# A change to a kernel

A Trainium2 kernel in raw Bass. Each change is traced through the code before it is run; then its result is given, and at the end why.

## The inputs

From the reference program:

~~~python
D_MODEL = 1024
BATCH = 1
SEQ = 1024
DEPTH = 1
DEC_BATCH = 8
DEC_SEQ = 16
PAST_LEN = 256
CHUNK = 64
ROPE_THETA = 10000.0
NORM_EPS = 1e-6
DA_HEADS = 4
DA_HEAD_DIM = 64
DA_V_DIM = 2 * DA_HEAD_DIM
DA_Q_BLOCK = 128
SW_HEADS = 8
SW_KV_HEADS = 2
SW_GROUP = SW_HEADS // SW_KV_HEADS
SW_HEAD_DIM = 64
WINDOW = 128
WINDOW_CHUNKS = WINDOW // CHUNK
MEM_TOKENS = 256
MEM_HEADS = 4
MEM_HEAD_DIM = 128
MEM_WIDTH = MEM_HEADS * MEM_HEAD_DIM
PEER_HEADS = 8
PEER_N_KEYS = 128
PEER_N_EXPERTS = PEER_N_KEYS * PEER_N_KEYS
PEER_KEY_DIM = 128
PEER_TOPK = 16
PEER_BLOCK = 256
DA_Q_COLS = DA_HEADS * 2 * DA_HEAD_DIM
DA_K_COLS = DA_HEADS * 2 * DA_HEAD_DIM
DA_V_COLS = DA_HEADS * DA_V_DIM
SW_Q_COLS = SW_HEADS * SW_HEAD_DIM
SW_KV_COLS = SW_KV_HEADS * SW_HEAD_DIM
GATE_COLS = 2 * D_MODEL
IN_COLS = DA_Q_COLS + DA_K_COLS + DA_V_COLS + SW_Q_COLS + 2 * SW_KV_COLS + GATE_COLS
kernel_name = "hybrid_diffattn_swa_peer_stream_step"
~~~

The reference program's inputs, by name, type and shape:

~~~text
x_prompt: float32 [1, 1024, 1024]
mem_prompt: float32 [1, 256, 1024]
x_sample: float32 [8, 16, 1024]
cache_diff_k: float32 [1, 8, 256, 4, 2, 64]
cache_diff_v: float32 [1, 8, 256, 4, 128]
cache_swa_k: float32 [1, 8, 128, 2, 64]
cache_swa_v: float32 [1, 8, 128, 2, 64]
cache_mem_k: float32 [1, 8, 256, 4, 128]
cache_mem_v: float32 [1, 8, 256, 4, 128]
norm_mix_g: float32 [1, 1024]
w_in: float32 [1, 1024, 4352]
lambda_q1: float32 [1, 64]
lambda_k1: float32 [1, 64]
lambda_q2: float32 [1, 64]
lambda_k2: float32 [1, 64]
diff_subln_g: float32 [1, 128]
swa_sinks: float32 [1, 8]
w_branch_a: float32 [1, 512, 1024]
w_branch_b: float32 [1, 512, 1024]
w_out: float32 [1, 1024, 1024]
norm_mem_g: float32 [1, 1024]
norm_memkv_g: float32 [1, 1024]
w_mem_q: float32 [1, 1024, 512]
w_mem_k: float32 [1, 1024, 512]
w_mem_v: float32 [1, 1024, 512]
w_mem_o: float32 [1, 512, 1024]
norm_ffn_g: float32 [1, 1024]
w_peer_q: float32 [1, 1024, 1024]
peer_keys1: float32 [1, 8, 128, 64]
peer_keys2: float32 [1, 8, 128, 64]
peer_u: float32 [1, 16384, 1024]
peer_v: float32 [1, 16384, 1024]
final_norm_g: float32 [1024]
~~~

## The kernel

This version passes the check below. Parts that the changes do not touch are left out, as marked.

~~~python
from contextlib import ExitStack
import numpy as np
import concourse.bass as bass
from concourse import mybir
F32 = mybir.dt.float32
F32R = mybir.dt.float32r
BF16 = mybir.dt.bfloat16
U32 = mybir.dt.uint32
ALU = mybir.AluOpType
ACT = mybir.ActivationFunctionType
AXX = mybir.AxisListType.X
P = 128
D = 1024
KD = D // P
TP = 1024
NB, TS = 8, 16
NT = 9
N = NT * P
EPS = 1e-6
CW = 512
ROPED, PLAIN = 3, 5
def along(ap, n):
    return ap.unsqueeze(2).to_broadcast([ap.shape[0], ap.shape[1], n])
def over(ap, n):
    return ap.unsqueeze(1).to_broadcast([ap.shape[0], n, ap.shape[1]])
def open_phase(nc, ctx, name):
    def sb(label, shape, dt=F32):
        return ctx.enter_context(nc.sbuf_tensor(f"{name}_{label}", shape, dt))
# ... lines 29 to 55 stand in the diff
        zs_out = [sem(f"zs_out{n}") for n in range(3)]
        t_ready = sem("t_ready")
        zt_ready = sem("zt_ready")
        zt_out = [sem(f"zt_out{n}") for n in range(3)]
        sk_out, copies = sem("sk_out"), sem("copies")
        H, ident = K["H"], K["ident"]
# ... lines 62 to 102 stand in the diff
                for n in range(3):
                    sp.wait_ge(zs_out[n], 16 * (3 * (ROPED + PLAIN + 1) + 1))
            @block.gpsimd
            def _(pool):
                pool.dma_start(S["swa_k_sample"][:, 0:P - TS, :], I["cache_swa_k"][:, TS:P, :]).then_inc(copies, 16)
                pool.dma_start(S["swa_v_sample"][:, 0:P - TS, :], I["cache_swa_v"][:, TS:P, :]).then_inc(copies, 16)
                pool.wait_ge(copies, 32)
            @block.scalar
            def _(act):
                act.sem_inc(zt_ready, 3)
# ... lines 113 to 124 stand in the diff
                    act.activation(zt[:, t % 3, :], tp[t % 3][:, :], ACT.Copy).then_inc(zt_ready, 1)
# ... lines 126 to 139 stand in the diff
                    act.wait_ge(zt_out[t % 3], 16 * (c * 3 + 1) + 64 * (t // 3))
                    act.activation(zt[:, t % 3, 0:P], tp[t % 3][:, 0:P], ACT.Copy).then_inc(zt_ready, 1)
                    act.wait_ge(zt_ready, c * NT + t + 1 + 3)
                    for kv in range(2):
                        for half in range(2):
                            act.dma_start(S["skt"][2 * kv:2 * kv + 2, 64 * half:64 * half + 64, t * P:t * P + P]
                                          .rearrange("j p n -> p j n"),
                                          zt[64 * kv:64 * kv + 64, t % 3, 0:P].unsqueeze(1).to_broadcast([64, 2, P]))\
                               .then_inc(zt_out[t % 3], 16)
                for n in range(3):
                    act.wait_ge(zt_out[n], 16 * (ROPED * 3 + 1) + 64 * 3)
            @block.vector
# ... lines 152 to 158 stand in the diff
                def normed(t):
                    dve.wait_ge(rooted, t + 1)
                    dve.reciprocal(K["rstd"][:, t:t + 1], std[:, t:t + 1])
                    dve.drain()
# ... lines 163 to 196 stand in the diff
            @block.tensor
            def _(pe):
# ... lines 199 to 205 stand in the diff
                def turn(c, t, blocks):
                    if blocks == 1:
                        pe.wait_ge(small, t + 1 + 3)
                    else:
                        pe.wait_ge(roped, c * NT + t + 1 + 3)
                    pe.wait_ge(zt_ready, c * NT + t + 1)
                    for j in range(blocks):
                        last = pe.transpose(tp[t % 3][:, j * P:(j + 1) * P], zs[:, t % 3, j * P:(j + 1) * P], ident[:, :])
# ... lines 214 to 252 stand in the diff
NH = 4
PAST = 256
NKS = PAST + TS
HALF = 64
SCALE = HALF ** -0.5
FAR = -1e30
LAM0 = 0.8 - 0.6
def at(pair, x):
    return pair * 2 + x // NT, x // NT, x % NT
def phase_diff(nc, sem, K, I, S):
    with ExitStack() as ctx:
        sb, ps = open_phase(nc, ctx, "diff")
        q = [sb(f"q{s}", [P, N]) for s in range(2)]
        k = [sb(f"k{s}", [P, N]) for s in range(2)]
        v = [sb(f"v{s}", [P, NT, P]) for s in range(2)]
        ck = [sb(f"ck{s}", [P, NB, NKS]) for s in range(2)]
        cv = [sb(f"cv{s}", [P, 2 * NB, P]) for s in range(2)]
        nv = [sb(f"nv{s}", [TS, NB, P]) for s in range(2)]
# ... lines 271 to 286 left out
        junk = sb("junk", [P, P])
# ... lines 288 to 299 left out
        OA = K["OA"]
# ... lines 301 to 304 left out
        with nc.Block() as block:
            @block.sync
            def _(sp):
                def load(h, s):
                    col = h * P
                    for dst, src in (
                        (q[s][:, :], S["zt"][h, :, :]),
                        (k[s][:, :], S["zt"][4 + h, :, :]),
                        (ck[s][:, :, 0:PAST], I["cache_diff_kt"][h].rearrange("p (b n) -> p b n", b=NB)),
                        (v[s][:, :, :], S["z"][3 * N:4 * N, col:col + P].rearrange("(t p) e -> p t e", p=P)),
                        (cv[s][:, :, :], I["cache_diff_v"][:, col:col + P].rearrange("(b p) e -> p b e", p=P)),
                        (nv[s][:, :, :], S["z"][3 * N + TP:4 * N, col:col + P].rearrange("(b p) e -> p b e", p=TS)),
# ... lines 317 to 332 left out
            def _(act):
                act.sem_inc(p_ready, 2)
                act.sem_inc(t_copied, 2)
# ... lines 336 to 338 left out
                def exponents(h, s, i):
                    n, a = h * NT + i, (s * NT + i) % 2
                    width = (i + 1) * P if i < 8 else NKS
                    for m in range(2):
                        act.wait_ge(m_ready, 2 * n + m + 1)
                        act.activation(pr[a][m][:, 0:width], sp_[m][:, 0:width], ACT.Exp, scale=SCALE,
                                       bias=negm[:, a, m:m + 1], accum_out=den[:, a, m:m + 1]).then_inc(p_ready, 1)
                def copy_turned(h, s, i):
                    n, a = h * NT + i, (s * NT + i) % 2
                    first = sum(groups[:i])
                    act.wait_ge(o_ready, n + 1)
                    for c in range(groups[i]):
                        g = first + c
                        bank = tp[(s * NG + g) % 2]
                        act.wait_ge(t_ready, h * NG + g + 1)
                        if i < 8:
                            w = min(4, i + 1 - 4 * c) * P
                            act.activation(wt[a][:, c * 4 * P:c * 4 * P + w],
                                           bank[:, :, :].rearrange("p j n -> p (j n)")[:, 0:w], ACT.Copy)\
                               .then_inc(t_copied, 1)
                        else:
                            for j in range(3):
                                rows = P if j < 2 else TS
                                last = act.activation(diag(wpad[0:rows, j, :]),
                                                      bank[0:rows, j, :].rearrange("p (b n) -> p b n", b=NB), ACT.Copy)
                            last.then_inc(t_copied, 1)
                def squares(h, s, i):
                    act.wait_ge(o_done, h * NT + i + 1 + 2)
                    act.activation(junk[:, :], OA[:, i, bass.ds(h * P, P)], ACT.Square,
                                   accum_out=K["sso"][:, bass.ds(h + NH * i, 1)])
                    act.drain()
                with act.Fori(0, 2) as pair:
                    for x in range(2 * NT + 3):
                        if x < 2 * NT:
                            exponents(*at(pair, x))
                        if 1 <= x <= 2 * NT:
                            copy_turned(*at(pair, x - 1))
                        if x >= 3:
                            squares(*at(pair, x - 3))
            @block.vector
            def _(dve):
                dve.sem_inc(o_done, 2)
                dve.wait_ge(lam_in, 16)
                dve.tensor_tensor(lprod[:, :, :], lam[:, 0:2, :], lam[:, 2:4, :], ALU.mult)
                dve.drain()
                dve.tensor_reduce(lsum[:, :], lprod[:, :, :], AXX, ALU.add).then_inc(lam_sum, 1)
                dve.wait_ge(lam_exp, 1)
                dve.scalar_tensor_tensor(out=neglam[:, :], in0=lexp[:, 1:2], scalar=-LAM0, in1=lexp[:, 0:1],
                                         op0=ALU.add, op1=ALU.subtract)
                dve.wait_ge(constants, 5)
                def maxima(h, s, i):
                    n, a = h * NT + i, (s * NT + i) % 2
                    width = (i + 1) * P if i < 8 else NKS
                    for m in range(2):
                        dve.wait_ge(s_ready, 2 * n + m + 1)
                        dve.tensor_reduce(mx[:, a, m:m + 1], sp_[m][:, 0:width], AXX, ALU.max)
                        dve.drain()
                        dve.tensor_scalar(negm[:, a, m:m + 1], mx[:, a, m:m + 1], -SCALE, None, ALU.mult)\
                           .then_inc(m_ready, 1)
                def samples(pair, s):
                    dve.drain()
                    dve.wait_ge(loaded[s], (pair + 1) * 96)
                    dve.tensor_copy(diag(qpad[:, :]), q[s][:, TP:N].rearrange("p (b n) -> p b n", b=NB))
                    dve.tensor_copy(ck[s][:, :, PAST:NKS], k[s][:, TP:N].rearrange("p (b n) -> p b n", b=NB))\
                       .then_inc(samples_in, 1)
                def combine(h, s, i):
                    n, a, r = h * NT + i, (s * NT + i) % 2, (s * NT + i) % 3
                    width = (i + 1) * P if i < 8 else NKS
# ... lines 407 to 411 left out
                    dve.scalar_tensor_tensor(out=pr[a][0][:, 0:width], in0=pr[a][1][:, 0:width], scalar=ratio[:, a:a + 1],
                                             in1=pr[a][0][:, 0:width], op0=ALU.mult, op1=ALU.add).then_inc(w_ready, 1)
# ... lines 414 to 429 left out
            def _(pe):
                pe.sem_inc(o_ready, 2)
                def scores(h, s, i):
                    n = h * NT + i
                    for m in range(2):
# ... lines 435 to 444 left out
                        width = (i + 1) * P
# ... lines 446 to 451 left out
                def turn(h, s, i):
                    n, a = h * NT + i, (s * NT + i) % 2
                    first = sum(groups[:i])
                    pe.wait_ge(w_ready, n + 1)
                    for c in range(groups[i]):
                        g = first + c
                        pe.wait_ge(t_copied, h * NG + g + 1)
                        bank = tp[(s * NG + g) % 2]
                        blocks = 3 if i == NT - 1 else min(4, i + 1 - 4 * c)
                        for j in range(blocks):
                            at = (4 * c + j) * P
                            w = TS if i == NT - 1 and j == 2 else P
                            last = pe.transpose(bank[0:w, j, :], pr[a][0][:, at:at + w], K["ident"][:, :])
                        last.then_inc(t_ready, 1)
# ... lines 466 to 493 left out
NKW = P + TS
def phase_window(nc, sem, K, I, S):
    with ExitStack() as ctx:
        sb, ps = open_phase(nc, ctx, "win")
# ... lines 498 to 528 left out
        OB = K["OB"]
        def diag(ap):
            return ap[:, 0:NB * (P + TS)].rearrange("p (b n) -> p b n", b=NB)[:, :, 0:TS]
        with nc.Block() as block:
# ... lines 533 to 563 left out
            def _(act):
                act.sem_inc(p_ready, 2)
                act.sem_inc(t_copied, 2)
                act.wait_ge(constants, 7)
                def exponents(j, s, i):
                    n, a, d = j * NT + i, (s * NT + i) % 2, (s * NT + i) % 3
                    width = P if i == 0 else 2 * P if i < 8 else NKW
# ... lines 571 to 575 left out
                def copy_turned(j, s, i):
# ... lines 577 to 579 left out
                    if i < NT - 1:
                        w = 2 if i == 0 else 4
                        act.activation(wt[a][:, 0:w, :], tp[a][:, 0:w, :], ACT.Copy).then_inc(t_copied, 1)
# ... lines 583 to 595 left out
            def _(dve):
                dve.sem_inc(o_done, 2)
# ... lines 598 to 600 left out
                def maxima(j, s, i):
                    n, a = j * NT + i, (s * NT + i) % 2
                    width = P if i == 0 else 2 * P if i < 8 else NKW
# ... lines 604 to 617 left out
                def finish(j, s, i):
# ... lines 619 to 625 left out
                    dve.tensor_tensor(OB[:, i, bass.ds(j * P, P)].rearrange("p (r e) -> p r e", r=2), op[a][:, :, :],
                                      along(rden[:, a, :], HALF), ALU.mult).then_inc(o_done, 1)
# ... lines 628 to 636 left out
            def _(pe):
                pe.sem_inc(o_ready, 2)
                def scores(j, s, i):
# ... lines 640 to 643 left out
                    for r in range(2):
# ... lines 645 to 650 left out
                        first = max(i - 1, 0) * P
                        width = (i + 1) * P - first
# ... lines 653 to 658 left out
                def turn(j, s, i):
                    n, a = j * NT + i, (s * NT + i) % 2
                    pe.wait_ge(p_ready, n + 1 + 2)
                    pe.wait_ge(t_copied, n + 1)
                    x = 0
                    for r in range(2):
                        for c in range(1 if i == 0 else 2):
                            w = TS if i == NT - 1 and c == 1 else P
                            last = pe.transpose(tp[a][0:w, x, :], pr[a][:, r, c * P:c * P + w], K["ident"][:, :])
                            x += 1
                    last.then_inc(t_ready, 1)
# ... lines 670 to 699 left out
def phase_merge(nc, sem, K, I, S):
    with ExitStack() as ctx:
        sb, ps = open_phase(nc, ctx, "merge")
# ... lines 703 to 718 left out
        junk = sb("junk", [P, D])
        tp = [ps(f"t{a}", [P, 4, P]) for a in range(2)]
        ya, yb, yo = ps("ya", [P, D]), ps("yb", [P, D]), ps("yo", [P, D])
        w_in, gsub_in, gates_in = sem("merge_w_in"), sem("gsub_in"), sem("gates_in")
# ... lines 723 to 730 left out
        H, OA, OB = K["H"], K["OA"], K["OB"]
        with nc.Block() as block:
            @block.sync
            def _(sp):
                sp.dma_start(gsub[:, :], I["diff_subln_g"]).then_inc(gsub_in, 16)
                sp.dma_start(wa[:, :, :], I["w_branch_a"].rearrange("(k p) n -> p k n", p=P)).then_inc(w_in, 16)
                sp.dma_start(wb[:, :, :], I["w_branch_b"].rearrange("(k p) n -> p k n", p=P)).then_inc(w_in, 16)
                sp.dma_start(wo[:, :, :], I["w_out"].rearrange("(k p) n -> p k n", p=P)).then_inc(w_in, 16)
                zg = S["z"][4 * N:8 * N, :].rearrange("(c t p) n -> t p c n", c=4, p=P)
                sp.dma_start(gates[:, :, :], zg[0]).then_inc(gates_in, 16)
                with sp.Fori(1, NT) as t:
                    sp.wait_ge(m_ready, t)
                    sp.dma_start(gates[:, :, :], zg[bass.ds(t, 1)].rearrange("a p c n -> (a p) c n")).then_inc(gates_in, 16)
            @block.scalar
            def _(act):
                act.sem_inc(t_copied, 2)
                act.activation(std[:, :], K["sso"][:, :], ACT.Sqrt, scale=1.0 / P, bias=K["eps"][:, 0:1]).then_inc(rooted, 1)
                act.wait_ge(gsub_ready, 1)
                act.activation(obn[:, :], OB[:, 0, :], ACT.Copy).then_inc(obn_ready, 1)
                def copy_branches(t, first):
                    at = 0 if first else 4 * t - 2
                    if not first:
                        act.wait_ge(y_ready, t)
                    act.wait_ge(t_ready, at + 1)
                    act.activation(oat[:, :, :], tp[0][:, :, :], ACT.Copy, scale=gsub1[:, 0:1]).then_inc(t_copied, 1)
                    act.wait_ge(t_ready, at + 2)
                    act.activation(obt[:, :, :], tp[1][:, :, :], ACT.Copy).then_inc(t_copied, 1)
# ... lines 758 to 760 left out
                def copy_merged(t, last_tile=False):
                    at = 4 * t + (2 if last_tile else 4)
                    act.wait_ge(out_ready, t + 1)
                    for x in range(2):
                        act.wait_ge(t_ready, at + x + 1)
                        act.activation(mt[:, 4 * x:4 * x + 4, :], tp[x][:, :, :], ACT.Copy).then_inc(t_copied, 1)
                def squares(t):
                    act.wait_ge(h_added, t + 1 + 1)
                    act.activation(junk[:, :], tile_of(H, t), ACT.Square, accum_out=K["ss"][:, bass.ds(t, 1)])
                    act.drain()
                copy_branches(0, True)
                open_gates(0)
                act.activation(obn[:, :], OB[:, 1, :], ACT.Copy).then_inc(obn_ready, 1)
                with act.Fori(1, NT - 1) as t:
                    copy_branches(t, False)
                    open_gates(t)
                    act.activation(obn[:, :], tile_of(OB, t + 1), ACT.Copy).then_inc(obn_ready, 1)
# ... lines 778 to 787 left out
            def _(dve):
                dve.sem_inc(h_added, 1)
                dve.wait_ge(gsub_in, 16)
                dve.tensor_scalar(gsub1[:, :], gsub[:, :], 1.0 - LAM0, None, ALU.mult).then_inc(gsub_ready, 1)
# ... lines 792 to 794 left out
                def normed(t):
                    dve.tensor_tensor(oan[:, :].rearrange("p (h e) -> p h e", h=NH),
                                      tile_of(OA, t).rearrange("p (h e) -> p h e", h=NH),
                                      along(rso[:, bass.ds(t * NH, NH)], P), ALU.mult).then_inc(oan_ready, 1)
                def merged(t, first):
# ... lines 800 to 806 left out
                    dve.tensor_tensor(m[:, :], ma[:, :], mb[:, :], ALU.add).then_inc(m_ready, 1)
                def residual(t):
                    dve.wait_ge(out_ready, t + 1 + 1)
                    dve.tensor_tensor(tile_of(H, t), tile_of(H, t), yo[:, :], ALU.add).then_inc(h_added, 1)
# ... lines 811 to 823 left out
            def _(pe):
                pe.sem_inc(out_ready, 1)
                pe.wait_ge(w_in, 48)
                def branches(t, first):
                    at = 0 if first else 4 * t - 2
# ... lines 829 to 847 left out
                def output(t, last_tile=False):
                    at = 4 * t + (2 if last_tile else 4)
# ... lines 850 to 869 left out
def phase_memory(nc, sem, K, I, S):
    with ExitStack() as ctx:
        sb, ps = open_phase(nc, ctx, "mem")
# ... lines 873 to 886 left out
        xn = sb("xn", [P, D])
        xt = sb("xt", [P, KD, P])
# ... lines 889 to 897 left out
        junk = sb("junk", [P, D])
# ... lines 899 to 903 left out
        m_in, w_in, g_in, cache_in = sem("mem_in"), sem("mem_w_in"), sem("mem_g_in"), sem("mem_cache_in")
        squared, rooted, padded = sem("mem_squared"), sem("mem_rooted"), sem("mem_padded")
        x_ready = sem("mem_x_ready")
        x_turned, xt_ready = sem("mem_x_turned"), sem("mem_xt_ready")
# ... lines 908 to 914 left out
        H, ident = K["H"], K["ident"]
        def diag(ap):
            return ap[:, 0:NB * (P + TS)].rearrange("p (b n) -> p b n", b=NB)[:, :, 0:TS]
        with nc.Block() as block:
# ... lines 919 to 938 left out
            def _(act):
# ... lines 940 to 956 left out
                def exponents(t):
                    act.wait_ge(m_ready, t + 1)
                    for h in range(4):
                        last = act.activation(pr[:, h, :], sp_[:, h, :], ACT.Exp, scale=MSCALE, bias=negm[:, h:h + 1],
                                              accum_out=den[:, h:h + 1])
# ... lines 962 to 968 left out
                def squares(t):
                    act.wait_ge(h_added, t + 1)
                    act.activation(junk[:, :], tile_of(H, t), ACT.Square, accum_out=K["ss"][:, bass.ds(t, 1)])
                    act.drain()
# ... lines 973 to 994 left out
            def _(dve):
# ... lines 996 to 1007 left out
                def normed(t):
                    dve.tensor_scalar(xn[:, :], tile_of(H, t), K["rstd"][:, bass.ds(t, 1)], None, ALU.mult)\
                       .then_inc(x_ready, 1)
# ... lines 1011 to 1045 left out
            def _(pe):
                mnt = [xt, pt]
                def turn(n):
                    pe.wait_ge(x_ready, n + 1)
                    for k in range(KD):
                        last = pe.transpose(tp[:, k, :], xn[:, k * P:(k + 1) * P], ident[:, :])
                    last.then_inc(x_turned, 1)
# ... lines 1053 to 1155 left out
def phase_retrieve(nc, sem, K, I, S):
    with ExitStack() as ctx:
        sb, ps = open_phase(nc, ctx, "top")
# ... lines 1159 to 1164 left out
        xn = sb("xn", [P, D])
        qt = xn[:, :].rearrange("p (h n) -> p h n", h=PH)
        xt = sb("xt", [P, KD, P])
# ... lines 1168 to 1193 left out
        w_in, g_in, iotas = sem("top_w_in"), sem("top_g_in"), sem("top_iotas")
        rooted, rstd_ready = sem("top_rooted"), sem("top_rstd_ready")
        x_ready, x_turned, xt_ready = sem("top_x_ready"), sem("top_x_turned"), sem("top_xt_ready")
# ... lines 1197 to 1206 left out
        H, ident = K["H"], K["ident"]
        batches = P // OH
        with nc.Block() as block:
            @block.sync
            def _(sp):
                sp.dma_start(g[:, :], I["norm_ffn_g"]).then_inc(g_in, 16)
                sp.dma_start(wq[:, :, :], I["w_peer_q"].rearrange("(k p) n -> p k n", p=P)).then_inc(w_in, 16)
                sp.dma_start(keys[:, :, :], I["peer_keys"].rearrange("h p n -> p h n")).then_inc(w_in, 16)
                sp.sem_inc(x_stored, 16)
                def store_x(t):
                    sp.wait_ge(xt_ready, t + 1)
                    sp.dma_start(S["xt"][bass.ds(t, 1)].rearrange("a p k n -> (a p) k n"), xt[:, :, :]).then_inc(x_stored, 16)
# ... lines 1219 to 1230 left out
            def _(pool):
                pool.sem_inc(pool_scaled, 2)
# ... lines 1233 to 1249 left out
            def _(act):
                act.sem_inc(w_copied, 4)
                act.sem_inc(act_scaled, 2)
                act.sem_inc(w_stored, 16)
                act.activation(std[:, :], K["ss"][:, :], ACT.Sqrt, scale=1.0 / D, bias=K["eps"][:, 0:1]).then_inc(rooted, 1)
                act.wait_ge(g_in, 16)
                act.wait_ge(rstd_ready, 1)
                def scores(t, s):
                    act.activation(xn[:, :], tile_of(H, t), ACT.Copy, scale=K["rstd"][:, bass.ds(t, 1)]).then_inc(x_ready, 1)
                    act.wait_ge(x_turned, t + 1)
# ... lines 1260 to 1262 left out
                    last.then_inc(xt_ready, 1)
                    act.wait_ge(q_ready, t + 1)
                    act.activation(qt[:, :, :], qp[:, :, :], ACT.Copy).then_inc(q_copied, 1)
# ... lines 1266 to 1275 left out
                def copy(t, b, r):
                    for x in range(2):
                        act.wait_ge(w_made, 32 * t + 2 * b + x + 1 + 4)
                        act.activation(tile_w[:, :, bass.ds(b * OH + 4 * x, 4)].rearrange("p j n -> p n j"),
                                       kp[2 * r + x][:, :].rearrange("p (n j) -> p n j", n=4), ACT.Copy).then_inc(w_copied, 1)
                def spread(t):
# ... lines 1282 to 1286 left out
                    act.activation(gt[:, :], tp[:, 2, :], ACT.Copy).then_inc(turned_ready, 1)
# ... lines 1288 to 1303 left out
            def _(dve):
# ... lines 1305 to 1316 left out
                def choose(t, s):
# ... lines 1318 to 1359 left out
                    dve.tensor_tensor(picked[:, 2, :].rearrange("p (k h) -> p h k", h=PH), above[:, :, :],
                                      along(rmass[:, :], TOP), ALU.mult).then_inc(picked_ready, 1)
# ... lines 1362 to 1388 left out
            def _(pe):
                pe.sem_inc(w_made, 4)
                def scores(t, again=True):
# ... lines 1392 to 1394 left out
                    last.then_inc(x_turned, 1)
                    if not again:
                        pe.wait_ge(w_in, 32)
                    pe.wait_ge(xt_ready, t + 1)
# ... lines 1399 to 1437 left out
TC = N // NH3
NY = 2 * NT
def phase_experts(nc, sem, K, I, S):
    with ExitStack() as ctx:
        sb, ps = open_phase(nc, ctx, "exp")
        xh, xl = sb("xh", [P, KD, N], F32R), sb("xl", [P, KD, N], F32R)
# ... lines 1444 to 1457 left out
        xh_ready, xl_ready = sem("ex_xh_ready"), sem("ex_xl_ready")
        u_in = [sem("ex_u_in0"), sem("ex_u_in1")]
        v_in = [sem("ex_v_in0"), sem("ex_v_in1")]
        w_in = [sem("ex_w_in0"), sem("ex_w_in1")]
# ... lines 1462 to 1470 left out
        H = K["H"]
        with nc.Block() as block:
            @block.sync
            def _(sp):
                def load_u(e, s):
                    sp.dma_start(u[s][:, :, :].rearrange("p k n -> p (k n)"),
                                 I["peer_u"][bass.ds(e, 1)].rearrange("a p n -> (a p) n")).then_inc(u_in[s], 16)
# ... lines 1478 to 1480 left out
                def load_w(e, s):
                    sp.dma_start(w[s][:, :, :], S["w"][:, :, bass.ds(e, 1), :].rearrange("p t a n -> p t (a n)"))\
                      .then_inc(w_in[s], 16)
                load_u(0, 0)
                for t in range(NT):
                    if t >= 2:
                        sp.wait_ge(xl_ready, t - 1)
                    sp.dma_start(v[t % 2][:, :], S["xt"][t].rearrange("p k n -> p (k n)")).then_inc(x_in[t % 2], 16)
# ... lines 1489 to 1491 left out
                sp.wait_ge(xl_ready, NT)
# ... lines 1493 to 1504 left out
            def _(act):
                act.sem_inc(h_taken, NH3)
                act.sem_inc(ah_ready, NH3)
                def high_u(e, s, turn):
                    act.wait_ge(u_in[s], 16 * (turn + 1))
                    act.activation(uh[s][:, :, :], u[s][:, :, :], ACT.Copy).then_inc(uh_ready, 1)
                def step(e, s, turn, next_turn):
# ... lines 1512 to 1514 left out
                    act.wait_ge(v_in[s], 16 * (turn + 1))
                    act.wait_ge(y_ready, NY * (e + 1))
                    act.activation(vh[s][:, :], v[s][:, :], ACT.Copy).then_inc(vh_ready, 1)
# ... lines 1518 to 1521 left out
                    def high_a(c):
                        act.wait_ge(p_ready, NH3 * e + c + 1 + NH3)
                        act.activation(ah[s][:, c * TC:(c + 1) * TC], prod[:, c, :], ACT.Copy).then_inc(ah_ready, 1)
# ... lines 1525 to 1528 left out
                for t in range(NT):
                    act.wait_ge(x_in[t % 2], 16 * (t // 2 + 1))
                    act.activation(xh[:, :, t * P:(t + 1) * P], v[t % 2][:, :].rearrange("p (k n) -> p k n", k=KD), ACT.Copy).then_inc(xh_ready, 1)
                act.wait_ge(xl_ready, NT)
# ... lines 1533 to 1538 left out
            def _(dve):
                dve.sem_inc(p_ready, NH3)
                dve.sem_inc(y_added, 4)
                def low_u(e, s):
                    dve.wait_ge(uh_ready, e + 1)
                    dve.tensor_tensor(ul[s][:, :, :], u[s][:, :, :], uh[s][:, :, :], ALU.subtract).then_inc(ul_ready, 1)
                def step(e, s, turn, first=False, last=False):
# ... lines 1546 to 1549 left out
                    dve.tensor_tensor(vl[s][:, :], v[s][:, :], vh[s][:, :], ALU.subtract).then_inc(vl_ready, 1)
                    dve.wait_ge(w_in[s], 16 * (turn + 1))
                    nb = TC // P
                    def weigh(c):
                        dve.wait_ge(h_taken, NH3 * e + c + 1 + NH3)
                        dve.wait_ge(ah_ready, NH3 * e + c + 1)
                        dve.tensor_tensor(prod[:, c, :].rearrange("p (b n) -> p b n", n=P),
                                          gel[:, c, :].rearrange("p (b n) -> p b n", n=P),
                                          w[s][:, c * nb:(c + 1) * nb, :], ALU.mult).then_inc(p_ready, 1)
                    def low_a(c):
                        dve.wait_ge(ah_ready, NH3 * e + c + 1 + NH3)
                        at = slice(c * TC, (c + 1) * TC)
                        dve.tensor_tensor(al[s][:, at], prod[:, c, :], ah[s][:, at], ALU.subtract).then_inc(al_ready, 1)
# ... lines 1563 to 1575 left out
                def add_up(e, s, lo=0, hi=NY):
                    for x in range(lo, hi):
                        dst = H[:, x // 2, (x % 2) * CW:(x % 2 + 1) * CW]
                        dve.wait_ge(y_ready, NY * e + x + 1 + 2 * NY)
                        dve.tensor_tensor(dst, dst, yp[(s * NY + x) % 4][:, :], ALU.add).then_inc(y_added, 1)
                low_u(0, 0)
                for t in range(NT):
                    dve.wait_ge(xh_ready, t + 1)
                    dve.tensor_tensor(xl[:, :, t * P:(t + 1) * P], v[t % 2][:, :].rearrange("p (k n) -> p k n", k=KD), xh[:, :, t * P:(t + 1) * P],
                                      ALU.subtract).then_inc(xl_ready, 1)
# ... lines 1586 to 1593 left out
            def _(pe):
                pe.sem_inc(h_ready, NH3)
                pe.sem_inc(y_ready, 2 * NY)
                def hidden(e, s, first=False):
                    pe.wait_ge(ul_ready, e + 1)
                    for c in range(NH3):
                        if first:
                            pe.wait_ge(xl_ready, (c + 1) * NT // NH3)
                        pe.wait_ge(h_taken, NH3 * e + c + 1)
                        at = slice(c * TC, (c + 1) * TC)
# ... lines 1604 to 1627 left out
def phase_final(nc, sem, K, I, S):
    with ExitStack() as ctx:
        sb, ps = open_phase(nc, ctx, "fin")
        g = sb("g", [P, D])
        std = sb("std", [P, NT])
        y = sb("y", [P, 3, D])
        junk = sb("junk", [P, D])
        g_in, rooted, y_ready = sem("fin_g_in"), sem("fin_rooted"), sem("fin_y_ready")
        stored = [sem(f"fin_stored{x}") for x in range(3)]
        H = K["H"]
        with nc.Block() as block:
            @block.sync
            def _(sp):
                sp.dma_start(g[:, :], I["final_norm_g"].partition_broadcast(P)).then_inc(g_in, 16)
                for x in range(3):
                    sp.sem_inc(stored[x], 16)
                with sp.Fori(0, 3) as i:
                    for x in range(3):
                        sp.wait_ge(y_ready, i * 3 + x + 1)
                        sp.dma_start(S["y"][bass.ds((i * 3 + x) * P, P), :], y[:, x, :]).then_inc(stored[x], 16)
# ... lines 1648 to 1650 left out
            def _(act):
                with act.Fori(0, NT) as t:
                    act.drain()
                    act.activation(junk[:, :], tile_of(H, t), ACT.Square, accum_out=K["ss"][:, bass.ds(t, 1)])
                act.drain()
                act.activation(std[:, :], K["ss"][:, :], ACT.Sqrt, scale=1.0 / D, bias=K["eps"][:, 0:1]).then_inc(rooted, 1)
            @block.vector
            def _(dve):
# ... lines 1659 to 1662 left out
                with dve.Fori(0, 3) as i:
                    for x in range(3):
                        t = i * 3 + x
                        dve.wait_ge(stored[x], 16 * (i + 1))
                        dve.scalar_tensor_tensor(out=y[:, x, :], in0=tile_of(H, t), scalar=K["rstd"][:, bass.ds(t, 1)],
                                                 in1=g[:, :], op0=ALU.mult, op1=ALU.mult).then_inc(y_ready, 1)
# ... lines 1669 to 1678 left out
def build(nc, I, O):
    with ExitStack() as ctx:
        def sem(name):
            return ctx.enter_context(nc.semaphore(name))
        def keep(name, shape, dt=F32):
            return ctx.enter_context(nc.sbuf_tensor(name, shape, dt))
        K = {
            "H": keep("H", [P, NT, D]),
            "ident": keep("ident", [P, P]),
            "eps": keep("eps", [P, 1]),
            "ss": keep("ss", [P, NT]),
            "rstd": keep("rstd", [P, NT]),
        }
        S = {n: nc.dram_tensor(f"s_{n}", shape, F32).ap() for n, shape in SCRATCH.items()}
        S.update(O)
        load_constants(nc, sem, K, I)
        for kept, phases in PHASES:
            with ExitStack() as scope:
                for name, shape in kept.items():
                    K[name] = scope.enter_context(nc.sbuf_tensor(name, shape, F32))
                for phase in phases:
                    phase(nc, sem, K, I, S)
SCRATCH = {
    "xt": (NT, P, KD, P),
    "w": (P, NT, NKEY, P),
    "zt": (ROPED * 4, P, N),
    "skt": (4, P, N),
}
OUTS = {
    "y": (N, D),
    "z": ((ROPED + PLAIN) * N, CW), "skv": (N, 256),
    "mk": (2 * P, CW), "mv": (2 * P, CW),
# ... lines 1711 to 1735 left out
def lay_out(a, np):
    cols = a["w_in"][0]
    cos, sin = rope_tables(np)
    return {
        "x_prompt": a["x_prompt"][0], "x_sample": a["x_sample"].reshape(N - TP, D),
        "norm_mix_g": a["norm_mix_g"][0].reshape(KD, P).T,
        "w_in": np.concatenate([cols[:, 0:1024], cols[:, 1536:2048], cols[:, 1024:1536], cols[:, 2304:4352],
                                cols[:, 2048:2304]], axis=1),
        "rope_cos": cos, "rope_sin": sin,
        "cache_diff_kt": a["cache_diff_k"][0].reshape(NB, PAST, NH, P).transpose(2, 3, 0, 1).reshape(NH, P, NB * PAST),
        "cache_diff_v": a["cache_diff_v"][0].reshape(NB * PAST, NH * P),
# ... lines 1747 to 1753 left out
        "cache_mem_kt": a["cache_mem_k"][0].transpose(2, 3, 0, 1).reshape(4, P, NB * NM),
        "cache_mem_v": a["cache_mem_v"][0].reshape(NB * NM, CW),
        "norm_ffn_g": a["norm_ffn_g"][0].reshape(KD, P).T, "w_peer_q": a["w_peer_q"][0],
        "peer_keys": np.concatenate([a[f"peer_keys{x}"][0].transpose(0, 2, 1) for x in (1, 2)], axis=1),
        "peer_u": a["peer_u"][0].reshape(NKEY, NKEY, KD, P).transpose(1, 3, 2, 0).reshape(NKEY, P, D),
        "peer_v": a["peer_v"][0].reshape(NKEY, NKEY, D),
        "final_norm_g": a["final_norm_g"],
        "swa_sinks": a["swa_sinks"][0],
        "cache_swa_k": a["cache_swa_k"][0].reshape(NB, P, P), "cache_swa_v": a["cache_swa_v"][0].reshape(NB, P, P),
    }
def give_back(o):
    z = o["z"].reshape(ROPED + PLAIN, N, CW)
    dk, dv, skv = z[1], z[3], o["skv"]
    return (
        o["y"][:TP].reshape(1, TP, D), o["y"][TP:].reshape(NB, TS, D),
        dk[:TP].reshape(1, 1, TP, NH, 2, HALF), dv[:TP].reshape(1, 1, TP, NH, P),
        skv[TP - P:TP, 0:P].reshape(1, 1, P, 2, HALF), skv[TP - P:TP, P:2 * P].reshape(1, 1, P, 2, HALF),
        o["mk"].reshape(1, 1, NM, 4, P), o["mv"].reshape(1, 1, NM, 4, P),
        dk[TP:].reshape(1, NB, TS, NH, 2, HALF), dv[TP:].reshape(1, NB, TS, NH, P),
# ... lines 1773 to 1779 stand in the diff
~~~

## The check

Each version is built for the chip and then run in the instruction-level simulator with its race detector on. The run must end, and the outputs must be finite and agree with the reference within bounds. A version can fail by a data race, a semaphore race, a deadlock, NaN or inf, wrong values, a read of memory that it has not written, or a refusal by the build. The simulator fills memory that was never written with NaN and refuses most reads of bytes that still belong to an earlier tile.

## Change 1, to the kernel above

~~~diff
--- before.py
+++ after.py
@@ -29,27 +29,31 @@
     def ps(label, shape, dt=F32):
         return ctx.enter_context(nc.psum_tensor(f"{name}_{label}", shape, dt))
     return sb, ps
+def part_of(ap, c, half, width):
+    return ap[:, bass.ds(c % 2, 1), 4 * half:4 * half + 4, 0:width].rearrange("p a k n -> p (a k) n")
 def phase_project(nc, sem, K, I, S):
     with ExitStack() as ctx:
         sb, ps = open_phase(nc, ctx, "proj")
         xn = sb("xn", [P, D])
-        xt = sb("xt", [P, KD, N])
+        xh, xl = sb("xh", [P, KD, N], F32R), sb("xl", [P, KD, N], F32R)
         g = sb("g", [P, KD])
-        w = sb("w", [P, 2, KD * CW])
+        w = sb("w", [P, KD // 2, CW])
+        wh, wl = sb("wh", [P, 2, KD, CW], F32R), sb("wl", [P, 2, KD, CW], F32R)
         cos = sb("cos", [P, NT, 64])
         sin = sb("sin", [P, NT, 64])
-        turned = sb("turned", [P, 3, CW])
-        straight = sb("straight", [P, 3, CW])
+        turned = sb("turned", [P, 2, CW])
         zs = sb("zs", [P, 3, CW])
         zt = sb("zt", [P, 3, CW])
-        junk = sb("junk", [P, D])
+        junk = zt[:, 0:2, :].rearrange("p a n -> p (a n)")
         std = sb("std", [P, NT])
         zp = [ps(f"z{n}", [P, CW]) for n in range(3)]
         tp = [ps(f"t{n}", [P, CW]) for n in range(3)]
         xp = ps("x", [P, D])
         x_in = [sem(f"x_in{t}") for t in range(NT)]
         g_in, tab_in, rooted, xn_ready = sem("g_in"), sem("tab_in"), sem("rooted"), sem("xn_ready")
-        x_turned, xt_ready = sem("x_turned"), sem("xt_ready")
+        x_turned, xs_ready = sem("x_turned"), sem("xs_ready")
+        xh_ready, xl_ready = sem("xh_ready"), sem("xl_ready")
+        wh_ready, wl_ready = sem("wh_ready"), sem("wl_ready")
         w_in = sem("w_in")
         z_ready = sem("z_ready")
         roped, plain, small = sem("roped_rows"), sem("plain_rows"), sem("window_rows")
@@ -62,41 +66,32 @@
         with nc.Block() as block:
             @block.sync
             def _(sp):
+                w_src = I["w_in"].rearrange("(k p) n -> p k n", p=P)
+                def load_half(c, half, width=CW):
+                    sp.dma_start(w[:, :, 0:width], w_src[:, 4 * half:4 * half + 4, bass.ds(c * CW, width)]).then_inc(w_in, 16)
                 sp.dma_start(H[:, 0, :], I["x_prompt"][0:P, :]).then_inc(x_in[0], 16)
                 sp.dma_start(g[:, :], I["norm_mix_g"]).then_inc(g_in, 16)
-                sp.dma_start(w[:, 0, :].rearrange("p (k n) -> p k n", k=KD),
-                             I["w_in"][:, 0:CW].rearrange("(k p) n -> p k n", p=P)).then_inc(w_in, 16)
+                load_half(0, 0)
                 sp.dma_start(H[:, 1, :], I["x_prompt"][P:2 * P, :]).then_inc(x_in[1], 16)
                 sp.dma_start(cos[:, :, :], I["rope_cos"].rearrange("(t p) d -> p t d", p=P)).then_inc(tab_in, 16)
                 sp.dma_start(sin[:, :, :], I["rope_sin"].rearrange("(t p) d -> p t d", p=P)).then_inc(tab_in, 16)
                 for t in range(2, NT):
                     src = I["x_prompt"][t * P:(t + 1) * P, :] if t < NT - 1 else I["x_sample"]
                     sp.dma_start(H[:, t, :], src).then_inc(x_in[t], 16)
-                sp.wait_ge(w_in, 16)
-                sp.dma_start(w[:, 1, :].rearrange("p (k n) -> p k n", k=KD),
-                             I["w_in"][:, CW:2 * CW].rearrange("(k p) n -> p k n", p=P)).then_inc(w_in, 16)
-                def store_rows(c, ready, first):
+                sp.wait_ge(wl_ready, 1)
+                load_half(0, 1)
+                def store_rows(c, ready, first, width=CW):
                     for t in range(NT):
+                        if t in (0, 5):
+                            sp.wait_ge(wl_ready, 2 * c + 2 + (t > 0))
+                            load_half(c + 1, int(t > 0), width)
                         sp.wait_ge(ready, (c - first) * NT + t + 1 + 3)
                         sp.dma_start(S["z"][bass.ds(c * N + t * P, P), :], zs[:, t % 3, :]).then_inc(zs_out[t % 3], 16)
-                def load_after(c):
-                    sp.wait_ge(w_in, 16 * (c + 2))
-                    sp.wait_ge(z_ready, (c + 1) * NT)
-                    sp.dma_start(w[:, bass.ds(c % 2, 1), :].rearrange("p a (k n) -> p (a k) n", k=KD),
-                                 I["w_in"][:, bass.ds((c + 2) * CW, CW)].rearrange("(k p) n -> p k n", p=P))\
-                      .then_inc(w_in, 16)
                 with sp.Fori(0, ROPED) as c:
                     store_rows(c, roped, 0)
-                    load_after(c)
-                with sp.Fori(ROPED, ROPED + PLAIN - 2) as c:
+                with sp.Fori(ROPED, ROPED + PLAIN - 1) as c:
                     store_rows(c, plain, ROPED)
-                    load_after(c)
-                for c in range(ROPED + PLAIN - 2, ROPED + PLAIN):
-                    store_rows(c, plain, ROPED)
-                    if c == ROPED + PLAIN - 2:
-                        sp.wait_ge(w_in, 16 * (c + 2))
-                        sp.dma_start(w[:, 0, 0:KD * 256].rearrange("p (k n) -> p k n", k=KD),
-                                     I["w_in"][:, 8 * CW:8 * CW + 256].rearrange("(k p) n -> p k n", p=P)).then_inc(w_in, 16)
+                store_rows(ROPED + PLAIN - 1, plain, ROPED, width=256)
                 for t in range(NT):
                     sp.wait_ge(small, t + 1 + 3)
                     sp.dma_start(S["skv"][t * P:t * P + P, :], zs[:, t % 3, 0:256]).then_inc(zs_out[t % 3], 16)
@@ -113,12 +108,21 @@
                 act.sem_inc(plain, 3)
                 for n in range(3):
                     act.sem_inc(zt_out[n], 16)
-                for t in range(NT):
+                def squares(t):
                     act.wait_ge(x_in[t], 16)
-                    act.activation(junk[:, :], H[:, t, :], ACT.Square, accum_out=K["ss"][:, t:t + 1])
+                    act.activation(junk, H[:, t, :], ACT.Square, accum_out=K["ss"][:, t:t + 1])
                     act.drain()
                     act.activation(std[:, t:t + 1], K["ss"][:, t:t + 1], ACT.Sqrt, scale=1.0 / D, bias=K["eps"][:, 0:1])\
                        .then_inc(rooted, 1)
+                def high_w(c, half, width=CW, reused=True):
+                    act.wait_ge(w_in, 16 * (2 * c + half + 1))
+                    if reused:
+                        act.wait_ge(z_ready, (c - 1) * NT)
+                    act.activation(part_of(wh, c, half, width), w[:, :, 0:width], ACT.Copy).then_inc(wh_ready, 1)
+                def high_x(t):
+                    act.wait_ge(xs_ready, t + 1 + 1)
+                    act.activation(xh[:, :, t * P:(t + 1) * P], xn[:, :].rearrange("p (k n) -> p k n", k=KD), ACT.Copy)\
+                       .then_inc(xh_ready, 1)
                 def store_turned(c, t):
                     act.wait_ge(t_ready, c * NT + t + 1)
                     act.wait_ge(zt_out[t % 3], 16 * (c * 3 + t // 3 + 1))
@@ -126,14 +130,33 @@
                     act.wait_ge(zt_ready, c * NT + t + 1 + 3)
                     act.dma_start(S["zt"][bass.ds(c * 4, 4), :, t * P:t * P + P].rearrange("j p n -> p j n"),
                                   zt[:, t % 3, :].rearrange("p (j n) -> p j n", j=4)).then_inc(zt_out[t % 3], 16)
-                with act.Fori(0, ROPED) as c:
+                squares(0)
+                high_w(0, 0, reused=False)
+                squares(1)
+                high_w(0, 1, reused=False)
+                for t in range(NT):
+                    high_x(t)
+                    if t + 2 < NT:
+                        squares(t + 2)
+                for t in range(NT):
+                    store_turned(0, t)
+                    if t in (2, 6):
+                        high_w(1, t // 6, reused=False)
+                with act.Fori(1, ROPED) as c:
                     for t in range(NT):
                         store_turned(c, t)
-                with act.Fori(ROPED, ROPED + PLAIN) as c:
+                        if t in (2, 6):
+                            high_w(c + 1, t // 6)
+                def plain_rows(c, width=CW):
                     for t in range(NT):
                         act.wait_ge(z_ready, c * NT + t + 1)
                         act.wait_ge(zs_out[t % 3], 16 * (c * 3 + t // 3 + 1))
                         act.activation(zs[:, t % 3, :], zp[t % 3][:, :], ACT.Copy).then_inc(plain, 1)
+                        if t in (2, 6):
+                            high_w(c + 1, t // 6, width)
+                with act.Fori(ROPED, ROPED + PLAIN - 1) as c:
+                    plain_rows(c)
+                plain_rows(ROPED + PLAIN - 1, width=256)
                 for t in range(NT):
                     c = ROPED
                     act.wait_ge(t_ready, c * NT + t + 1)
@@ -152,7 +175,7 @@
             def _(dve):
                 dve.sem_inc(roped, 3)
                 dve.sem_inc(small, 3)
-                dve.sem_inc(xt_ready, 1)
+                dve.sem_inc(xs_ready, 1)
                 for n in range(3):
                     dve.sem_inc(zs_out[n], 16)
                 dve.wait_ge(g_in, 16)
@@ -163,34 +186,59 @@
                     dve.wait_ge(x_turned, t + 1)
                     dve.tensor_scalar(xn[:, :], H[:, t, :], K["rstd"][:, t:t + 1], None, ALU.mult).then_inc(xn_ready, 1)
                     dve.wait_ge(x_turned, t + 2)
-                    dve.tensor_tensor(xt[:, :, t * P:(t + 1) * P], xp[:, :].rearrange("p (k n) -> p k n", k=KD),
-                                      along(g[:, :], P), ALU.mult).then_inc(xt_ready, 1)
+                    dve.tensor_tensor(xn[:, :].rearrange("p (k n) -> p k n", k=KD), xp[:, :].rearrange("p (k n) -> p k n", k=KD),
+                                      along(g[:, :], P), ALU.mult).then_inc(xs_ready, 1)
+                def low_x(t):
+                    dve.wait_ge(xh_ready, t + 1)
+                    at = slice(t * P, (t + 1) * P)
+                    dve.tensor_tensor(xl[:, :, at], xn[:, :].rearrange("p (k n) -> p k n", k=KD), xh[:, :, at], ALU.subtract)\
+                       .then_inc(xl_ready, 1)
+                def low_w(c, half, width=CW):
+                    dve.wait_ge(wh_ready, 2 * c + half + 1)
+                    dve.tensor_tensor(part_of(wl, c, half, width), w[:, :, 0:width], part_of(wh, c, half, width), ALU.subtract)\
+                       .then_inc(wl_ready, 1)
                 def rope(c, t, heads, ready):
                     n, width = t % 3, heads * 64
                     z3 = zp[n][:, 0:width].rearrange("p (h d) -> p h d", d=64)
-                    r3 = turned[:, n, 0:width].rearrange("p (h d) -> p h d", d=64)
-                    s3 = straight[:, n, 0:width].rearrange("p (h d) -> p h d", d=64)
+                    r3 = turned[:, t % 2, 0:width].rearrange("p (h d) -> p h d", d=64)
+                    s3 = zs[:, n, 0:width].rearrange("p (h d) -> p h d", d=64)
                     dve.wait_ge(z_ready, c * NT + t + 1)
+                    dve.wait_ge(zs_out[n], 16 * (c * 3 + t // 3 + 1))
                     dve.tensor_tensor(s3, z3, over(cos[:, t, :], heads), ALU.mult)
                     dve.tensor_tensor(r3[:, :, 0:32], z3[:, :, 32:64], over(sin[:, t, 0:32], heads), ALU.mult)
                     dve.tensor_tensor(r3[:, :, 32:64], z3[:, :, 0:32], over(sin[:, t, 32:64], heads), ALU.mult)
                     dve.drain()
-                    dve.wait_ge(zs_out[n], 16 * (c * 3 + t // 3 + 1))
                     if width < CW:
                         dve.tensor_copy(zs[:, n, width:2 * width], zp[n][:, width:2 * width])
                         dve.drain()
-                    dve.tensor_tensor(zs[:, n, 0:width], straight[:, n, 0:width], turned[:, n, 0:width], ALU.add)\
+                    dve.tensor_tensor(zs[:, n, 0:width], zs[:, n, 0:width], turned[:, t % 2, 0:width], ALU.add)\
                        .then_inc(ready, 1)
+                low_w(0, 0)
                 normed(0)
+                low_w(0, 1)
+                low_x(0)
                 dve.wait_ge(tab_in, 32)
-                for t in range(NT):
-                    if t < NT - 1:
-                        normed(t + 1)
-                    rope(0, t, 8, roped)
+                for t in range(1, NT + 2):
+                    if t < NT:
+                        normed(t)
+                    if t >= 2:
+                        rope(0, t - 2, 8, roped)
+                    if t < NT:
+                        low_x(t)
+                    if t == NT:
+                        low_w(1, 0)
+                low_w(1, 1)
                 with dve.Fori(1, ROPED) as c:
                     dve.drain()
                     for t in range(NT):
                         rope(c, t, 8, roped)
+                        if t in (3, 7):
+                            low_w(c + 1, t // 7)
+                with dve.Fori(ROPED, ROPED + PLAIN - 1) as c:
+                    for half in range(2):
+                        low_w(c + 1, half)
+                for half in range(2):
+                    low_w(ROPED + PLAIN, half, width=256)
                 dve.drain()
                 for t in range(NT):
                     rope(ROPED + PLAIN, t, 2, small)
@@ -199,7 +247,7 @@
                 pe.sem_inc(x_turned, 1)
                 def turn_x(t):
                     pe.wait_ge(xn_ready, t + 1)
-                    pe.wait_ge(xt_ready, t + 1)
+                    pe.wait_ge(xs_ready, t + 1)
                     for k in range(KD):
                         last = pe.transpose(xp[:, k * P:(k + 1) * P], xn[:, k * P:(k + 1) * P], ident[:, :])
                     last.then_inc(x_turned, 1)
@@ -214,39 +262,40 @@
                     last.then_inc(t_ready, 1)
                 def project(c, t, width, slot, ready):
                     pe.wait_ge(ready, c * NT + t + 1)
+                    at = slice(t * P, (t + 1) * P)
                     for k in range(KD):
-                        if slot is None:
-                            rhs = w[:, 0, k * width:(k + 1) * width]
-                        else:
-                            rhs = w[:, bass.ds(slot, 1), k * width:(k + 1) * width].rearrange("p a n -> p (a n)")
-                        last = pe.matmul(zp[t % 3][:, 0:width], xt[:, k, t * P:(t + 1) * P], rhs,
-                                         start=(k == 0), stop=(k == KD - 1))
+                        high = wh[:, bass.ds(slot, 1), k, 0:width].rearrange("p a n -> p (a n)")
+                        low = wl[:, bass.ds(slot, 1), k, 0:width].rearrange("p a n -> p (a n)")
+                        pe.matmul(zp[t % 3][:, 0:width], xh[:, k, at], high, start=(k == 0), stop=False)
+                        pe.matmul(zp[t % 3][:, 0:width], xh[:, k, at], low, start=False, stop=False)
+                        last = pe.matmul(zp[t % 3][:, 0:width], xl[:, k, at], high, start=False, stop=(k == KD - 1))
                     last.then_inc(z_ready, 1)
                 turn_x(0)
-                pe.wait_ge(w_in, 16)
+                pe.wait_ge(wl_ready, 2)
                 for t in range(NT):
                     if t < NT - 1:
                         turn_x(t + 1)
-                    pe.wait_ge(xt_ready, t + 2)
+                    pe.wait_ge(xl_ready, t + 1)
                     project(0, t, CW, 0, roped)
-                    if t > 0:
-                        turn(0, t - 1, 4)
+                    if t >= 2:
+                        turn(0, t - 2, 4)
+                turn(0, NT - 2, 4)
                 turn(0, NT - 1, 4)
                 with pe.Fori(1, ROPED) as c:
-                    pe.wait_ge(w_in, 16 * (c + 1))
+                    pe.wait_ge(wl_ready, 2 * c + 2)
                     for t in range(NT):
                         project(c, t, CW, c % 2, roped)
                         if t > 0:
                             turn(c, t - 1, 4)
                     turn(c, NT - 1, 4)
                 with pe.Fori(ROPED, ROPED + PLAIN) as c:
-                    pe.wait_ge(w_in, 16 * (c + 1))
+                    pe.wait_ge(wl_ready, 2 * c + 2)
                     for t in range(NT):
                         project(c - ROPED, t, CW, c % 2, plain)
-                pe.wait_ge(w_in, 16 * (ROPED + PLAIN + 1))
+                pe.wait_ge(wl_ready, 2 * (ROPED + PLAIN) + 2)
                 pe.wait_ge(plain, PLAIN * NT + 3)
                 for t in range(NT):
-                    project(0, t, 256, None, small)
+                    project(0, t, 256, 0, small)
                     if t > 0:
                         turn(ROPED, t - 1, 1)
                 turn(ROPED, NT - 1, 1)
@@ -1773,7 +1822,7 @@
         o["swa_k_sample"].reshape(1, NB, P, 2, HALF), o["swa_v_sample"].reshape(1, NB, P, 2, HALF),
     )
 PHASES = [
-    ({"OA": [P, NT, CW], "OB": [P, NT, CW], "sso": [P, NH * NT]},
-     [phase_project, phase_diff, phase_window, phase_merge]),
+    ({}, [phase_project]),
+    ({"OA": [P, NT, CW], "OB": [P, NT, CW], "sso": [P, NH * NT]}, [phase_diff, phase_window, phase_merge]),
     ({}, [phase_memory, phase_retrieve, phase_experts, phase_final]),
 ]
~~~

### Trace

1. The hunks, in order.
- Allocation: `xt` becomes `xh`/`xl` (F32R). `w` becomes a half-size staging buffer with `wh`/`wl`. `straight` goes, `turned` has two slots, and `junk` becomes a view of `zt[:, 0:2, :]`. New semaphores are `xs_ready`, `xh_ready`, `xl_ready`, `wh_ready` and `wl_ready`.
- SP: weights arrive as halves through `load_half`, gated by `wl_ready`. `load_after` goes.
- ACT: `squares`, `high_w` and `high_x` are interleaved, then come the `store_turned` loops with `high_w` at t = 2 and 6.
- DVE: `normed` writes the scaled tile back into `xn`. `low_x` and `low_w` are new, and `rope` uses `zs` in place of `straight`.
- PE: three matmuls per k, gated by `xl_ready` and `wl_ready`. In block 0, `turn` lags by two tiles.
- PHASES: `OA`, `OB` and `sso` are kept only from phase_diff on.

2. Space, in bytes per partition.
- Phase: xn 4096, xh and xl 73728, g 32, w 8192, wh and wl 65536, cos and sin 4608, turned 4096, zs 6144, zt 6144, std 36. The sum is 172612.
- Kept: H 36864, ident 512, eps 4, ss 36, rstd 36, which is 37452.
- Total: 210064. The Trainium skill's SBUF page puts about 208 KiB in reach on trn2, so about 2,700 bytes remain. Moving `OA`/`OB` out makes this possible, and the printed project lines use neither.
- PSUM stays at 3 + 3 + 2 = 8 banks.

3. Operands. `wh[:, bass.ds(slot, 1), k, 0:width]` has shape [P, 1, width] and folds to [P, width]. `part_of` folds a size-1 dim. F32R tiles written by ACT Copy and DVE subtract already appear in phase_experts. A matmul output is 512 fp32, which is one bank.

4. Does the single `w` staging buffer get overwritten early? `load_half(0, 1)` follows `wl_ready` 1. In `store_rows`, t = 0 waits for 2c + 2 and t = 5 for 2c + 3. Each value means the previous half was read by `low_w`, which itself waited for `wh_ready`, so ACT had read it too. Only one load is in flight, so `w_in` counts are exact.

5. Is `xn` safe with its two uses? `normed(t)` writes the scaled rows, PE transposes them, and after `x_turned` t + 2 DVE overwrites `xn` with the gained transpose. `high_x(t)` waits for `xs_ready` t + 2 (initially 1), and `low_x(t)` waits for `xh_ready` t + 1. The next `normed` comes after `low_x(t)` on DVE, with a drain between. Every reader is ordered.

6. Does `junk` inside `zt` collide with the turned rows? All `squares` precede every `store_turned` on ACT, and each drains. No DMA reads `zt` before `store_turned(0, 0)`. No collision. It does mean ACT finishes the whole x prologue before touching turned rows, so the order of ACT against PE needs running.

7. First trips.
- ACT runs `squares(0)`, `high_w(0, 0)`, `squares(1)`, `high_w(0, 1)`. DVE does `low_w(0, 0)` first, which releases SP's second half.
- PE `turn_x(0)` needs `xn_ready` 1, which `normed(0)` gives. `high_x(0)` and `low_x(0)` follow.
- PE t = 0 does `turn_x(1)`, then `project(0, 0)`. PE t = 1 does `turn_x(2)`, then `project(0, 1)`.
- DVE t = 2 does `normed(2)`, `rope(0, 0)`, `low_x(2)`. `rope(0, 0)` needs `z_ready` 1, which is met.
- PE t = 2 does `turn_x(3)`, `project(0, 2)`, `turn(0, 0)`. All waits are met so far.

8. Middle trips: who raises `zt_ready` while PE goes on? `turn` waits `pe.wait_ge(zt_ready, c * NT + t + 1)`. The initial value is 3, from `act.sem_inc(zt_ready, 3)`. Its other increments sit on the `zt` copies: the `store_turned` activations and the final window loop.
- PE t = 2: `turn(0, 0)` needs 1. Met.
- PE t = 3: `turn_x(4)`, `project(0, 3)`, `turn(0, 1)` needs 2. Met.
- PE t = 4: `turn_x(5)`, `project(0, 4)`, `turn(0, 2)` needs 3. Met.
- PE t = 5: `turn_x(6)`, `project(0, 5)`, `turn(0, 3)` needs 4. This requires one `store_turned` copy.

9. Where is ACT then? Its code is `for t in range(NT): high_x(t)` with `squares(t + 2)`, and only after that loop `for t in range(NT): store_turned(0, t)`. So `store_turned(0, 0)` comes after `high_x(8)`.
- `high_x(7)` waits for `xs_ready` 9, which is the initial 1 plus the xs writes of tiles 0 to 7.
- The xs write of tile 7 in `normed(7)` waits for `x_turned` 9, which is the initial 1 plus `turn_x(0)` to `turn_x(7)`.
- `turn_x(7)` is issued by PE at t = 6, after `turn(0, 3)` at t = 5.

The cycle is: PE `turn(0, 3)` waits for ACT `store_turned(0, 0)`, behind ACT `high_x(7)`, which waits for DVE `normed(7)`, which waits for PE `turn_x(7)`, behind PE `turn(0, 3)`. The LDWEIGHTS pull-ahead does not help, since `turn_x(7)` writes through matmul-type instructions, which the skill's TensorE page says stay in program order.

10. Could another path break it? The three free `zt_ready` credits cover only turns 0 to 2. The old ACT prologue needed only `x_in`, so it ended without PE and `store_turned` could begin at once. Now it needs all nine `turn_x`, of which PE has issued seven (0 to 6). No other printed line raises `zt_ready` or `x_turned`. The cycle does not depend on timing.

11. Remaining places, briefly.
- SP in block 0 at t = 5 waits for `wl_ready` 3. That is `low_w(1, 0)` after `rope(0, 7)`, whose `zs_out[1]` need of 48 is met by stores 1 and 4. No second cycle there.
- `rope` writes `zs` after its `zs_out` wait, which moved ahead of the first write. `turned` alternates with drains between.
- `high_w` for reused slots waits for `z_ready` (c − 1) · NT, the end of that slot's last reading block.

12. Weighing. Space, operands and the orderings traced in the prologue close. The cycle of steps 8 and 9 is met on every schedule, in the first column block, before any row of `zt` is stored. The forecast is that PE, ACT and DVE stop waiting on each other, and the run ends in a deadlock.

Verdict before the run: it deadlocks (chance of passing: 3 in 100).

### Result

The version deadlocked.

~~~text
DeadlockException: Deadlock detected!
simulate(): machine quiescent with 16 timeline(s) still parked — deadlock:
  Core 0: DVE waits for PE, PE waits for ACT, ACT waits for DVE.
  The program has branches, so an instruction said to be still to come may never run.
  Core 0: DVE is stuck at I-978 (TensorTensor, kernel.py:189): x_turned (Sem114) is 8 and must be >= 9. PE I-1543 (Matmult, kernel.py:252) would add 1, but comes 12 instructions after I-1530, where PE is stuck; 1 more instruction would add to it.
  Core 0: PE is stuck at I-1530 (Matmult, kernel.py:261): zt_ready (Sem129) is 3 and must be >= 4. ACT I-443 (Activation, kernel.py:129) would add 1, but comes 3 instructions after I-43
~~~

## Trying a fix

Steps 8 and 9 found this cycle. The message shows DVE at `x_turned` 8 of 9, tile 7's `normed`, and PE at `zt_ready` 3 of 4, `turn(0, 3)`. The ACT line is cut short, but its wait for DVE fits `high_x(7)`, ahead of `store_turned(0, 0)`.

~~~diff
--- before.py
+++ after.py
@@ -135,12 +135,13 @@
                 squares(1)
                 high_w(0, 1, reused=False)
-                for t in range(NT):
-                    high_x(t)
-                    if t + 2 < NT:
-                        squares(t + 2)
-                for t in range(NT):
-                    store_turned(0, t)
-                    if t in (2, 6):
-                        high_w(1, t // 6, reused=False)
+                for t in range(2, NT):
+                    squares(t)
+                for t in range(NT + 2):
+                    if t < NT:
+                        high_x(t)
+                    if t >= 2:
+                        store_turned(0, t - 2)
+                    if t in (4, 8):
+                        high_w(1, t // 8, reused=False)
                 with act.Fori(1, ROPED) as c:
                     for t in range(NT):
~~~

`store_turned(0, t - 2)` follows `high_x(t)`; its `turn(0, t - 2)` needs `turn_x(t + 1)` and `low_x(t)`, neither behind a later ACT step. All `squares` now come first, so `junk` cannot overwrite stored `zt` rows. `high_w(1, 1)` follows `high_x(8)`, so DVE can reach `low_w(1, 0)` and release its load. Counts and space stay unchanged. The main risk is a fault in the later column blocks, which the first run never reached. Chance of passing: 88 in 100.

The patched version passed the check.

The pass confirms that running `store_turned(0, t - 2)` after `high_x(t)` opens the cycle, and that the later column blocks finish; the patched version was not run on a chip. The patch cures the fault. It gives up the interleaving of `squares` with `high_x`: `high_x(0)` now stands behind all nine `x_in` waits. That move keeps `junk` ahead of the first `zt` copy, but no run tested it alone. The printed code shows no other place to mend.

## Why change 1 failed

The rule is that each engine executes its waits in program order, so the free `zt_ready` credits must last until ACT reaches its first turned copy. It comes from the code and from the message. Before the change the ACT prologue waited only for `x_in`, which no other compute engine's progress held back, and that kept `store_turned` within PE's reach. A chip would hang too (not run): the Trainium skill's page on hangs lists unsatisfiable semaphore waits.

The trace in hindsight. The forecast was right, by the real cause. Steps 8 and 9 decided it, and both hold. The counts of steps 2 and 11 agree on a recount: 210064 bytes, and 48 for `zs_out[1]`. Step 11's claim of no second cycle through `wl_ready` 3 holds as well: `low_w(1, 0)` comes before `rope(0, 8)`, the one that needs store 5. The failing run stopped before that point, but the patched version keeps that order on DVE and passed. Its pass also bears out the space count of step 2 as far as the build checks it.

To carry over. When a prologue on one engine gains waits on another engine's progress, count the free credits that let that other engine proceed before the prologue's end, and run the first trip that needs one more than they give.
